# A change to a kernel

A Trainium2 kernel in Tile. Each change is traced through the code before it is run; then its result is given, and at the end why.

## The inputs

From the reference program:

~~~python
D_MODEL = 1024
BATCH = 1
SEQ = 512
DEPTH = 2
DEC_BATCH = 8
DEC_SEQ = 1
PAST_LEN = 4096
PAGE_SIZE = 128
N_EVEN = (DEPTH + 1) // 2
N_ODD = DEPTH // 2
HALF = D_MODEL // 2
GLA_H = 4
GLA_DV = HALF // GLA_H
GLA_DK = GLA_DV // 2
GLA_KW = GLA_H * GLA_DK
GLA_VW = GLA_H * GLA_DV
GLA_LR = 16
GLA_TAU = 16.0
CHUNK = 64
LRU_W = HALF
LRU_H = 8
LRU_BW = LRU_W // LRU_H
CONV_W = 4
RG_C = 8.0
S5_W = HALF
S5_GH = 16
S5_G = S5_W // S5_GH
S5_P = 64
HG_H = 4
HG_D = HALF // HG_H
HG_W = HG_H * HG_D
D_FF = ((8 * D_MODEL // 3 + 255) // 256) * 256
EVEN_SPLITS = (GLA_KW, GLA_KW, GLA_VW, GLA_VW, GLA_LR, LRU_W, LRU_W)
ODD_SPLITS = (S5_W, HG_W, HG_W, HG_W, HG_W)
EVEN_IN = sum(EVEN_SPLITS)
ODD_IN = sum(ODD_SPLITS)
EVEN_OUT = GLA_VW + LRU_W
ODD_OUT = S5_W + HG_W
ALPHA = (2.0 * DEPTH) ** 0.25
BETA = (8.0 * DEPTH) ** -0.25
LN_EPS = 1e-5
RMS_EPS = 1e-6
kernel_name = 'hybrid_gla_rglru_s5_hgrn2_step'
~~~

The reference program's inputs, by name, type and shape:

~~~text
x_prompt: float32 [1, 512, 1024]
x_sample: float32 [8, 1, 1024]
c_prompt: float32 [1, 1024]
c_sample: float32 [8, 1024]
state_gla: float32 [1, 8, 4, 64, 128]
state_rglru_conv: float32 [1, 8, 3, 512]
state_rglru_h: float32 [1, 8, 512]
state_s5_re: float32 [1, 8, 32, 64]
state_s5_im: float32 [1, 8, 32, 64]
state_hgrn: float32 [1, 8, 4, 128, 128]
ev_w_in: float32 [1, 1024, 2576]
ev_gla_w_lr: float32 [1, 16, 256]
ev_gla_b_lr: float32 [1, 256]
ev_gla_norm_g: float32 [1, 128]
ev_conv_w: float32 [1, 4, 512]
ev_conv_b: float32 [1, 512]
ev_lru_w_r: float32 [1, 8, 64, 64]
ev_lru_b_r: float32 [1, 512]
ev_lru_w_i: float32 [1, 8, 64, 64]
ev_lru_b_i: float32 [1, 512]
ev_lru_lam: float32 [1, 512]
ev_w_out: float32 [1, 1024, 1024]
od_w_in: float32 [1, 1024, 2560]
od_s5_lam_re: float32 [1, 32, 64]
od_s5_lam_im: float32 [1, 32, 64]
od_s5_log_dt: float32 [1, 32]
od_s5_b_re: float32 [1, 32, 64, 16]
od_s5_b_im: float32 [1, 32, 64, 16]
od_s5_c_re: float32 [1, 32, 16, 64]
od_s5_c_im: float32 [1, 32, 16, 64]
od_s5_d: float32 [1, 512]
od_s5_w_glu: float32 [1, 512, 512]
od_s5_b_glu: float32 [1, 512]
hg_lb_logits: float32 [2, 512]
od_hg_norm_g: float32 [1, 128]
od_w_out: float32 [1, 1024, 1024]
w_ada: float32 [2, 1024, 6144]
b_ada: float32 [2, 6144]
ln_g: float32 [2, 2, 1024]
ln_b: float32 [2, 2, 1024]
ffn_w_in: float32 [2, 1024, 5632]
ffn_w_out: float32 [2, 2816, 1024]
~~~

## The kernel

This version passes the check below. Parts that the changes do not touch are left out, as marked.

~~~python
import math
from contextlib import ExitStack, contextmanager
import concourse.bass as bass
from concourse import mybir
from concourse.masks import make_identity
F32 = mybir.dt.float32
F32R = mybir.dt.float32r
I32 = mybir.dt.int32
U8 = mybir.dt.uint8
AF = mybir.ActivationFunctionType
ALU = mybir.AluOpType
PSUM = bass.MemoryType.PSUM
DRAM = bass.MemoryType.DRAM
D = 1024
KD = 8
SEQ = 512
HP = 256
HS = 4
HN = HP + HS
DFF = 2816
KF = 22
NCH = 4
# ... lines 23 to 34 left out
def build(tc, I, O):
    nc = tc.nc
    V, S, G, T, SY = nc.vector, nc.scalar, nc.gpsimd, nc.tensor, nc.sync
    with ExitStack() as ctx:
        def pool(n, b=1, **k):
            return ctx.enter_context(tc.tile_pool(name=n, bufs=b, **k))
# ... lines 41 to 44 left out
        tmp = pool("tmp", 6)
        ps = {}
        @contextmanager
        def psum(na, nm, name):
            with tc.tile_pool(name="pA" + name, bufs=na, space=PSUM, reuse_waits="tile") as pa:
                with tc.tile_pool(name="pM" + name, bufs=nm, space=PSUM, reuse_waits="tile") as pm:
# ... lines 51 to 55 left out
        def mx():
            return ps["M"].tile([128, 512], F32, tag="mx", name="mx")
        def t2k(nm):
            return tmp.tile([128, 2, HN], F32, tag="t2k", name=nm)
        def act(out, in_, f, bias=None, scale=None):
            k = {}
            if bias is not None:
                k["bias"] = bias
            if scale is not None:
                k["scale"] = scale
            last["act"] = S.activation(out, in_, f, **k)
            if f == AF.Ln and "load" in last:
                tc.add_manual_dep(last["act"].ins, last.pop("load").ins.name, NOSYNC, reason="table order")
        last = {}
        NOSYNC = mybir.DependencyInfo(mybir.DependencyClass.NoSync, mybir.DependencyReason.DATA)
        def ln_exp_tables():
            i = S.preload_act_table_set("natural_log_exp_and_others")
            tc.add_manual_dep(i.ins, last["act"].ins.name, NOSYNC, reason="table order")
            last["load"] = i
        def tt(out, a, b, op):
            V.tensor_tensor(out=out, in0=a, in1=b, op=op)
        def add(out, a, b):
            tt(out, a, b, ALU.add)
        def sub(out, a, b):
            tt(out, a, b, ALU.subtract)
        def mul(out, a, b):
            tt(out, a, b, ALU.mult)
        def stt(out, a, s, b, op0, op1):
            V.scalar_tensor_tensor(out=out, in0=a, scalar=s, in1=b, op0=op0, op1=op1)
        def ts(out, a, s1, s2, op0, op1):
            V.tensor_scalar(out=out, in0=a, scalar1=s1, scalar2=s2, op0=op0, op1=op1)
        def ts1(out, a, s1, op0):
            V.tensor_scalar(out=out, in0=a, scalar1=s1, scalar2=None, op0=op0)
        def bc(ap, shape):
            return ap.to_broadcast(shape)
        def hv(ap):
            return ap.rearrange("p (h t) -> p h t", h=2)
# ... lines 93 to 98 left out
        kc = cst.tile([128, 4], F32, name="kc")
# ... lines 100 to 102 left out
        def transpose(out, in_, base=0):
            k = in_.shape[0]
            T.transpose(out, in_, ident[base:base + k, base:base + k])
        plan = []
        units = []
        class WS:
# ... lines 109 to 151 left out
            def ada(self):
                while self.i < len(units) and plan[units[self.i][0]][0] == "ada":
                    p_, _, r = self.take()
# ... lines 155 to 165 left out
        def mm3(acc, w, a, ks, first=True, last=True, koff=0):
# ... lines 167 to 219 left out
        hhi = big.tile([128, KD, 2, HN], F32R, name="hhi")
        hlo = big.tile([128, KD, 2, HN], F32R, name="hlo")
# ... lines 222 to 227 left out
        def vb(nm, j=0, n=1):
            return vB[:, vB_off[nm] + j:vB_off[nm] + j + n]
# ... lines 230 to 242 left out
        def split(hi, lo, src):
            S.copy(hi, src)
            sub(lo, src, hi.bitcast(F32))
        def smp8(ap):
            return ap.rearrange("p (h b) -> p h b", h=2)
# ... lines 248 to 269 left out
        m8 = cst.tile([128, 8], F32, name="m8")
        sel = cst.tile([128, 9], F32, name="sel")
        sc1 = cst.tile([128, 8, 9], F32, tag="gg", name="sc1")
        with tc.tile_pool(name="st", bufs=1, reuse_waits="tile") as st:
# ... lines 274 to 286 left out
            def loadx(f):
                cs = slice(256 * f, 256 * f + 256)
# ... lines 289 to 408 left out
            for hd in range(4):
                rw = slice(32 * hd, 32 * hd + 32)
# ... lines 411 to 523 left out
        def after_ln():
            e = ExitStack()
            e.enter_context(tc.issue_after(lnt["dve"].ins))
            e.enter_context(tc.issue_after(lnt["pool"].ins))
            return e
# ... lines 529 to 533 left out
        def gate1(l, ch):
            g = cst.tile([128, 8, 9], F32, tag="gt1", name="gt1", bufs=2)
            ts1(g, mod[l][:, ch * 8:ch * 8 + 8, :], 1.0, ALU.add)
            return g
        def unit(kind, c0, j, evac, a=h, ks=range(8)):
            w = ws.get(kind, c0, 0, j)
            acc = acc_tile()
            mm3(acc, w, a, ks)
            evac(j, acc)
            ws.ada()
        def mmh(acc, w, a, ks, hf, first=True, last=True, koff=0):
# ... lines 545 to 562 left out
        def ffn(l, mid=None):
            with psum(3, 2, f"f{l}"), tc.tile_pool(name=f"ff{l}", bufs=1, reuse_waits="tile") as fp:
# ... lines 565 to 631 left out
        def out_proj(a, ks, gt1, lnargs):
            for mp in range(3):
                for j in range(2):
                    unit("out", 256 * mp, j, lambda j, acc: evac_y(2 * mp + j, acc, gt1), a, ks)
            prep = ln_prep(*lnargs)
            w2 = []
            def mms(accs, jh):
                if jh is None:
                    w2.extend(ws.get("out", 768, 0, j) for j in range(2))
                else:
                    mmh(accs[jh[0]], w2[jh[0]], a, ks, jh[1])
            last_pair(gt1, mms)
            for hf in range(2):
                with tc.high_priority(offset=(2 - hf) * HIGH):
                    layer_norm(hf, prep)
# ... lines 647 to 668 left out
        def sc_diag(P32, nt, dk, lv, lh, rh):
            hpt = 128 // dk
            for par in range(hpt):
                r0 = par * dk
                p = mx()
                for t_ in range(nt):
                    for c in range(NCH):
                        for b in range(4):
                            cs = slice(c * 128 + 32 * b, c * 128 + 32 * b + 32)
# ... lines 678 to 683 left out
        def sc_off(P, nt, dk, lv, lh, rh):
            hpt = 128 // dk
# ... lines 686 to 688 left out
            for par in range(hpt):
                r0 = par * dk
# ... lines 691 to 703 left out
        def sc_join(P, P32, nt, dk):
            hpt = 128 // dk
# ... lines 706 to 727 left out
        def la_state(Sc, nt, dk, ktok, vtok, Tc, out_p):
            hpt = 128 // dk
            for c in range(NCH):
                pd = mx()
                for hd in range(nt * hpt):
                    t_, r0 = hd // hpt, (hd % hpt) * dk
                    T.matmul(pd[r0:r0 + dk, t_ * 128:(t_ + 1) * 128], ktok[:, c, t_, r0:r0 + dk], vtok[:, c, hd],
                             start=True, stop=True, skip_group_check=True)
                if c == 0:
                    S.copy(Sc[:, 0].rearrange("p a b -> p (a b)"), pd[:, :nt * 128])
                else:
                    for t_ in range(nt):
                        stt(Sc[:, c, t_], Sc[:, c - 1, t_], Tc[:, t_, c:c + 1], pd[:, t_ * 128:(t_ + 1) * 128],
                            ALU.mult, ALU.add)
            G.dma_start(out_p.rearrange("(t h) k v -> (h k) t v", h=hpt), Sc[:, NCH - 1])
        def la_out(hd, nt, dk, P, vtok, Sc, qhat, gn, sg, y, ys):
            hpt = 128 // dk
            t_, r0 = hd // hpt, (hd % hpt) * dk
            po = mx()
            for c in range(NCH):
                cs = slice(c * 128, (c + 1) * 128)
                T.matmul(po[:, cs], vtok[:, c, hd], P[:, hd, c], start=True, stop=(c == 0))
                if c:
                    T.matmul(po[:, cs], Sc[r0:r0 + dk, c - 1, t_], qhat[r0:r0 + dk, t_, cs], start=False, stop=True)
            sq = tmp.tile([128, 512], F32, tag="t2k", name="sqo")
            act(sq, po, AF.Square)
            pr = mx()
            T.matmul(pr, ones_rms, sq, start=True, stop=True)
            act(sq, pr, AF.Ln, bias=EPS_RMS)
            act(sq, sq, AF.Exp, scale=-0.5)
# ... lines 758 to 767 stand in the diff
            sub(vp[:, :, 8:16], v_s, vp[:, :, 0:8])
            V.tensor_copy(vp[:, :, 16:24], vp[:, :, 0:8])
            for hh in range(hpt):
                kv = kp.rearrange("p (t h) b -> p t h b", h=hpt)[:, :, hh]
                V.tensor_copy(kv[:, :, 0:8].bitcast(F32R), k_s)
                V.tensor_copy(kv[:, :, 8:16], kv[:, :, 0:8])
                sub(kv[:, :, 16:24], k_s, kv[:, :, 0:8])
# ... lines 775 to 813 stand in the diff
            mul(ys, o_s, sq)
            stt(ys, ys, gn, sg_s, ALU.mult, ALU.mult)
            return ys
        def even_mixer():
            with ExitStack() as es:
                mp_ = es.enter_context(tc.tile_pool(name="ev", bufs=1, reuse_waits="tile"))
                def m4(nm):
                    return mp_.tile([128, 2, SEQ], F32, tag="m4", name=nm, bufs=5)
                def m8t(nm):
                    return mp_.tile([128, 4, SEQ], F32, tag="m8", name=nm, bufs=3)
                def smt(nm, n):
                    return mp_.tile([128, n, 8], F32, name=nm)
                def r2(nm):
                    return mp_.tile([128, 3 + 512 + 8], F32, tag="r2", name=nm, bufs=7)
                def evac(dst, dst_s, scale=None, f=None):
                    def run(j, acc):
                        act(hv(dst[:, j]), acc[:, :, 0:HP], f or AF.Copy, scale=scale)
                        act(smp8(dst_s[:, j]), acc[:, :, HP:HN], f or AF.Copy, scale=scale)
                    return run
                wlr = tmp.tile([16, 256], F32, tag="t2k", name="wlr")
                G.dma_start(wlr, I["ev_gla_w_lr"][0])
                wrg = mp_.tile([128, 2, 4, 128], F32, name="wrg")
                G.memset(wrg, 0.0)
                for n, nm in enumerate(("ev_lru_w_r", "ev_lru_w_i")):
                    for hh in range(2):
                        G.dma_start(wrg[hh * 64:hh * 64 + 64, n, :, hh * 64:hh * 64 + 64],
                                    I[nm][0].rearrange("(m h) i j -> h i m j", h=2)[hh])
                cst_s = r2("cst_s")[0:24, 0:512]
                G.dma_start(cst_s, I["state_rglru_conv"][0].rearrange("b j c -> (b j) c"))
# ... lines 843 to 861 left out
                qs, ks_ = m4("qs"), m4("ks")
                q_s, k_s = smt("q_s", 2), smt("k_s", 2)
# ... lines 864 to 868 left out
                L = m4("L")
# ... lines 870 to 889 left out
                V.tensor_tensor_scan(out=bf, data0=rmask.rearrange("p n t -> p (n t)"),
                                     data1=L.rearrange("p a t -> p (a t)"), initial=0.0, op0=ALU.mult, op1=ALU.add)
                a_s = smt("a_s", 2)
                act(a_s, L_s, AF.Exp, scale=1.0 / 16.0)
                P = m8t("P").rearrange("p a (c t) -> p a c t", c=NCH)
# ... lines 895 to 898 left out
                v_s = smt("v_s", 4)
                ev_v = v_tok(vtok, v_s)
                qf, kf = qs.rearrange("p a t -> p (a t)"), ks_.rearrange("p a t -> p (a t)")
                def level(lv):
                    hb = 1 << lv
                    v3 = lambda t: t.rearrange("p (n two h) -> p n two h", two=2, h=hb)
                    nb = 1024 // (2 * hb)
                    X = m4("X")
                    Xf = X.rearrange("p a t -> p (a t)")
                    mid = bc(v3(bf)[:, :, 0, hb - 1:hb], [128, nb, hb])
                    sub(v3(Xf)[:, :, 1, :], v3(bf)[:, :, 1, :], mid)
                    sub(v3(Xf)[:, :, 0, :], mid, v3(bf)[:, :, 0, :])
                    act(Xf, Xf, AF.Exp, scale=1.0 / 16.0)
                    mul(v3(Xf)[:, :, 1, :], v3(Xf)[:, :, 1, :], v3(qf)[:, :, 1, :])
                    mul(v3(Xf)[:, :, 0, :], v3(Xf)[:, :, 0, :], v3(kf)[:, :, 0, :])
                    if lv < 5:
                        sc_diag(P32, 2, 64, lv, X, X)
                    else:
                        sc_off(P, 2, 64, lv, X, X)
# ... lines 918 to 960 left out
                def lru_b(m):
# ... lines 962 to 965 left out
                    for hf in range(2):
                        ts_ = slice(HP * hf, HP * hf + HP)
                        V.tensor_tensor_scan(out=yL[:, m, hf, 0:HP], data0=E[:, ts_], data1=U[:, ts_],
                                             initial=yL[:, m, 0, HP - 1:HP] if hf else 0.0, op0=ALU.mult, op1=ALU.add)
# ... lines 970 to 996 left out
                sub(khf.rearrange("p (n t) -> p n t", t=128), bc(last, [128, 8, 128]), b3)
                act(khf, khf, AF.Exp, scale=1.0 / 16.0)
                mul(khf, khf, kf)
                Tc = mp_.tile([128, 2, NCH], F32, name="Tc")
                act(Tc.rearrange("p a c -> p (a c)"), last.rearrange("p n o -> p (n o)"), AF.Exp, scale=1.0 / 16.0)
                ktok = m4("ktok").rearrange("p b (c a v) -> p (b c) a v", c=2, a=2)
                la_tok(ktok, khat, 2)
                Sc = m4("Sc").rearrange("p b (c a v) -> p (b c) a v", c=2, a=2)
                la_state(Sc, 2, 64, ktok, vtok, Tc, O[2][0, 0])
                sg = m8t("sg")
                sg_s = smt("sg_s", 4)
                for i in range(2):
                    for j in range(2):
                        unit("in", 1024 + 256 * i, j, evac(sg[:, 2 * i:2 * i + 2], sg_s[:, 2 * i:2 * i + 2], f=AF.Silu))
                p = mx()
                for m in range(4):
                    transpose(p[0:11, m * 128:(m + 1) * 128], xt[:, m])
                cvo = r2("cvo")[0:11, 0:512]
                V.tensor_copy(cvo, p[0:11])
                G.dma_start(O[4][0, 0], cvo[0:3])
                G.dma_start(O[5][0, :, 2, :], cvo[3:11])
                p = mx()
                for m in range(4):
                    transpose(p[0:9, m * 128:(m + 1) * 128], hl[:, m])
                hlo_ = r2("hlo_")[0:9, 0:512]
# ... lines 1022 to 1028 stand in the diff
                    for j in range(2):
                        unit("in", 2064 + 256 * i, j, lambda j, acc: gr(2 * i + j, acc))
                gt1 = gate1(0, 2)
                for hd in range(4):
                    split(hhi[:, hd], hlo[:, hd], yA[:, hd])
                for m in range(4):
                    split(hhi[:, 4 + m], hlo[:, 4 + m], yL[:, m])
                out_proj(h, list(range(8)), gt1, (0, 0, (0, 3, 4)))
        BATd = dr.tile([128, 32, 128], F32, name="BATd")
        CAd = dr.tile([128, 32, 128], F32, name="CAd")
        Kd = dr.tile([128, 32, 128], F32, name="Kd")
        ROTd = dr.tile([128, 2, 16, 64], F32, name="ROTd")
        s5c = cst.tile([128, 3, 16], F32, name="s5c")
        def s5_prep(sp):
            if True:
                def tl(nm, sh):
                    return sp.tile([128] + sh, F32, name=nm)
                def wt(nm, sh, parts=128):
                    return sp.tile([parts] + sh, F32, tag="W", name=nm, bufs=4)
                def kt8(nm, sh, parts=128):
                    return sp.tile([parts] + sh, F32, tag="k8", name=nm)
                pin = sp.tile([32, 3, 64], F32, name="pin")
                ld = sp.tile([32, 1], F32, name="ld")
                SY.dma_start(pin[:, 0], I["od_s5_lam_re"][0])
                SY.dma_start(pin[:, 1], I["od_s5_lam_im"][0])
                SY.dma_start(ld, I["od_s5_log_dt"].rearrange("o g -> g o"))
                V.tensor_copy(pin[:, 2], bc(ld, [32, 64]))
                pin2 = tmp.tile([32, 3, 2, 64], F32, tag="t2k", name="pin2")
# ... lines 1057 to 1093 left out
                def unit(v, n):
                    mul(t1[:, :n], v[:, 0], v[:, 0])
                    mul(t2[:, :n], v[:, 1], v[:, 1])
                    add(t1[:, :n], t1[:, :n], t2[:, :n])
                    ts(t1[:, :n], t1[:, :n], -0.5, 1.5, ALU.mult, ALU.add)
                    tt(v, v, bc(t1[:, :n].unsqueeze(1), [128, 2, n]), ALU.mult)
# ... lines 1100 to 1137 left out
                for par in range(2):
                    rw = slice(64 * par, 64 * par + 64)
# ... lines 1140 to 1146 left out
                rot = kt8("rot", [2, 16, 64])
# ... lines 1148 to 1150 left out
                L = 1
# ... lines 1152 to 1209 left out
                CS = tmp.tile([128, 32, 16], F32, tag="t2k", name="CS")
# ... lines 1211 to 1249 left out
                for ih in range(2):
# ... lines 1251 to 1254 left out
                    for ch in range(2):
                        kp = wt("kp", [16, 64])
# ... lines 1257 to 1259 left out
        def odd_mixer():
            with psum(2, 4, "o"), tc.tile_pool(name="od", bufs=1, reuse_waits="tile") as mp_:
                def m8t(nm, sh=(4, SEQ), dt=F32):
                    return mp_.tile([128] + list(sh), dt, tag="m8", name=nm, bufs=6)
                def strm(nm, sh):
                    return mp_.tile([128] + list(sh), F32, tag="strm", name=nm, bufs=2)
                def smt(nm, n):
                    return mp_.tile([128, n, 8], F32, name=nm)
                Ud = dr.tile([4, 128, 8, 64], F32, name="Ud")
                Usd = dr.tile([4, 128, 8], F32, name="Usd")
                Yd = dr.tile([4, 128, 8, 64], F32, name="Yd")
                Ysd = dr.tile([4, 128, 8], F32, name="Ysd")
                u8 = mp_.tile([128, 32, 81], F32, tag="m10", name="u8", bufs=2)
                X = mp_.tile([128, 32, 73], F32, tag="m10", name="X", bufs=2)
                u_s = smt("u_s", 4)
                ut = m8t("ut", (4, 8, 64))
                def ev_u(m, acc):
                    S.copy(ut[:, m].rearrange("p j (h n) -> p h n j", h=2),
                           acc[:, :, 0:HP].rearrange("p h (n j) -> p h n j", j=8))
                    V.tensor_copy(smp8(u_s[:, m]), acc[:, :, HP:HN])
                    SY.dma_start(Ud[m], ut[:, m])
                first_units([(lambda j=j: ws.get("in", 0, 0, j), lambda acc, j=j: ev_u(j, acc)) for j in range(2)])
                for j in range(2):
                    unit("in", 256, j, lambda j, acc: ev_u(2 + j, acc))
                    affine(last["act"], range(4 * j, 4 * j + 4))
                with after_ln():
                    G.memset(u8, 0.0)
                    G.memset(X[:, :, 0:1], 0.0)
                SY.dma_start(Usd.rearrange("m p b -> p m b"), u_s)
                for e in range(8):
                    SY.dma_start(u8[e * 16:(e + 1) * 16, :, 8:72], Ud[:, :, 7 - e, :].rearrange("m (g h) n -> h (m g) n", h=16))
                SY.dma_start(u8[0:16, :, 0:8], Usd.rearrange("m (g h) b -> h (m g) b", h=16))
# ... lines 1292 to 1297 stand in the diff
                    ts(hv(Fg[:, m]), sf[:, :, 0:HP], lbt[:, 1, m:m + 1], lbt[:, 0, m:m + 1], ALU.mult, ALU.add)
# ... lines 1299 to 1334 stand in the diff
                    for j in range(2):
                        bt = strm("bt", (6, 128))
                        SY.dma_start(bt[:, :np_], BATd[:, 2 * p0 + np_ * j:2 * p0 + np_ * (j + 1)])
                        bts.append(bt)
                    pw = [mx(), mx()]
                    for pr in range(np_):
                        for par in range(2):
                            for n in range(2):
                                T.matmul(pw[n][64 * par:64 * par + 64, pr * 72:(pr + 1) * 72],
                                         bts[(2 * pr + par) // np_][:, (2 * pr + par) % np_, 64 * n:64 * n + 64], u8[:, 2 * (p0 + pr) + par, 0:72],
                                         start=True, stop=True, skip_group_check=True)
                    wv = [t[:, :np_ * 72].rearrange("p (a b) -> p a b", b=72) for t in pw]
                    c_, s_ = rot[:, 0, p0:p0 + np_], rot[:, 1, p0:p0 + np_]
                    v0, v1 = vr[:, 0, p0:p0 + np_], vr[:, 1, p0:p0 + np_]
                    t1 = tmp.tile([128, 6, 64], F32, tag="t2k", name="rt1")[:, :np_]
                    t2 = tmp.tile([128, 6, 64], F32, tag="t2k", name="rt2")[:, :np_]
                    mul(v0, wv[0][:, :, 8:72], c_)
                    mul(t1, wv[1][:, :, 8:72], s_)
                    add(v0, v0, t1)
                    mul(v1, wv[1][:, :, 8:72], c_)
                    mul(t2, wv[0][:, :, 8:72], s_)
# ... lines 1356 to 1434 stand in the diff
                    if lv < 5:
                        sc_diag(P32, 4, 128, lv, U, F)
                    else:
                        sc_off(P, 4, 128, lv, U, F)
                    v3 = lambda t: t.rearrange("p a (n two h) -> p (a n) two h", two=2, h=1 << lv)
                    sh = [128, 4 * SEQ // (2 << lv), 1 << lv]
                    tv = v3(Fg)[:, :, :, 0]
# ... lines 1442 to 1516 stand in the diff
        ffn(1)
_INS = ['x_prompt', 'x_sample', 'c_prompt', 'c_sample', 'state_gla', 'state_rglru_conv', 'state_rglru_h',
        'state_s5_re', 'state_s5_im', 'state_hgrn', 'ev_w_in', 'ev_gla_w_lr', 'ev_gla_b_lr', 'ev_gla_norm_g',
        'ev_conv_w', 'ev_conv_b', 'ev_lru_w_r', 'ev_lru_b_r', 'ev_lru_w_i', 'ev_lru_b_i', 'ev_lru_lam', 'ev_w_out',
        'od_w_in', 'od_s5_lam_re', 'od_s5_lam_im', 'od_s5_log_dt', 'od_s5_b_re', 'od_s5_b_im', 'od_s5_c_re',
        'od_s5_c_im', 'od_s5_d', 'od_s5_w_glu', 'od_s5_b_glu', 'hg_lb_logits', 'od_hg_norm_g', 'od_w_out',
        'w_ada', 'b_ada', 'ln_g', 'ln_b', 'ffn_w_in', 'ffn_w_out']
_OUTS = [(1, 512, 1024), (8, 1, 1024), (1, 1, 4, 64, 128), (1, 8, 4, 64, 128), (1, 1, 3, 512), (1, 8, 3, 512),
         (1, 1, 512), (1, 8, 512), (1, 1, 32, 64), (1, 8, 32, 64), (1, 1, 32, 64), (1, 8, 32, 64),
         (1, 1, 4, 128, 128), (1, 8, 4, 128, 128)]
def kernel(**inputs):
# ... lines 1528 to 1537 left out
    for i, shape in enumerate(_OUTS):
        outs.append(nc.dram_tensor(f"out_{i}_dram", shape, F32, kind="ExternalOutput").ap())
# ... lines 1540 to 1543 left out
~~~

## The check

Each version is built for the chip and then run in the instruction-level simulator with its race detector on. The run must end, and the outputs must be finite and agree with the reference within bounds. A version can fail by a data race, a semaphore race, a deadlock, NaN or inf, wrong values, a read of memory that it has not written, or a refusal by the build. The simulator fills memory that was never written with NaN and refuses most reads of bytes that still belong to an earlier tile. Tile gives a tile its slot at its first write; tiles of one tag take their slots in the order in which the code first writes them, while other ready work may be reordered; a deadlock over slots is found when the kernel is built. The race detector takes semaphore waits and drains, with what follows from them, as order. Queue order serves between TensorE's matmuls and transposes, except in the row-tile case below; on another engine it does not order a compute instruction's write after an earlier compute instruction's read, whatever the distance. It also counts as data races, when nothing orders them, two engines on one PSUM bank and 32-partition quadrant, reads included; two matmuls from different row tiles of one tiling mode into one bank and quadrant; and two Pool instructions in which different Q7 cores both read or both write the same 16 partitions, the cores being counted from each operand's start partition. A wait on an engine's compute instruction covers its earlier compute instructions. Most reads of SBUF or PSUM bytes last written under another tensor's name are refused, padding included.

## Change 1, to the kernel above

~~~diff
--- before.py
+++ after.py
@@ -758,10 +758,10 @@
             stt(y[:, :, 0:HP], hv(po), gn, hv(sq), ALU.mult, ALU.mult)
             mul(y[:, :, 0:HP], y[:, :, 0:HP], hv(sg[:, hd]))
             V.tensor_copy(y[:, :, HP:HN], smp8(ys[:, hd]))
-        def la_samples(mp_, vd, nt, dk, q_s, k_s, a_s, v_s, sg_s, gn, s_in, s_out):
+        def la_samples(mp_, vds, nt, dk, q_s, k_s, a_s, v_s, s_in, s_out, res):
             hpt = 128 // dk
-            vp = mp_.tile([128, 4, 32], F32, name="vp")
-            kp = mp_.tile([128, 4, 32], F32, name="kp")
+            vp = tmp.tile([128, 4, 32], F32, tag="t2k", name="vp")
+            kp = tmp.tile([128, 4, 32], F32, tag="t2k", name="kp")
             V.memset(vp, 0.0)
             V.memset(kp, 0.0)
             V.tensor_copy(vp[:, :, 0:8].bitcast(F32R), v_s)
@@ -775,39 +775,48 @@
             pt = mx()
             transpose(pt[:, 0:128], vp.rearrange("p a b -> p (a b)"))
             transpose(pt[:, 128:256], kp.rearrange("p a b -> p (a b)"))
-            kT = tmp.tile([128, nt, 128], F32R, tag="t2k", name="kT")
-            V.tensor_copy(kT, bc(kc[:, 3:4].unsqueeze(1), [128, nt, 128]))
-            for hd in range(4):
-                t_, r0 = hd // hpt, (hd % hpt) * dk
-                V.tensor_copy(kT[32 * hd:32 * hd + 32, t_, r0:r0 + dk], pt[32 * hd:32 * hd + 32, 128 + r0:128 + r0 + dk])
+            kT = mp_.tile([128, 128], F32R, name="kT")
+            if hpt == 1:
+                V.tensor_copy(kT, pt[:, 128:256])
+            else:
+                V.tensor_copy(kT, bc(kc[:, 3:4], [128, 128]))
+                for hd in range(4):
+                    r0 = (hd % hpt) * dk
+                    V.tensor_copy(kT[32 * hd:32 * hd + 32, r0:r0 + dk], pt[32 * hd:32 * hd + 32, 128 + r0:128 + r0 + dk])
+            vT = mp_.tile([128, 128], F32, name="vT")
+            V.tensor_copy(vT, pt[:, 0:128])
             qm = mp_.tile([128, nt, 8, hpt], F32, name="qm")
             V.memset(qm, 0.0)
             for hh in range(hpt):
                 V.tensor_copy(qm[hh * dk:hh * dk + dk, :, :, hh], q_s[hh * dk:hh * dk + dk])
-            tt(vd.bitcast(F32R), bc(pt[:, 0:128].unsqueeze(1), [128, 8, 128]), bc(m8.unsqueeze(2), [128, 8, 128]), ALU.mult)
-            po = mx()
-            for t_ in range(nt):
-                for bh in range(2):
+            o_s = mp_.tile([128, 4, 8], F32, name="o_s")
+            yield
+            for bh in range(2):
+                vd = vds()
+                tt(vd.bitcast(F32R), bc(vT.unsqueeze(1), [128, 4, 128]), bc(m8[:, 4 * bh:4 * bh + 4].unsqueeze(2), [128, 4, 128]), ALU.mult)
+                for t_ in range(nt):
                     s0 = tmp.tile([128, 4, 128], F32, tag="t2k", name="s0")
                     G.dma_start(s0, s_in[4 * bh:4 * bh + 4, t_ * hpt:(t_ + 1) * hpt].rearrange("b h k v -> (h k) b v"))
                     pk = mx()
                     rw = slice(32 * hpt * t_, 32 * hpt * (t_ + 1))
-                    T.matmul(pk, kT[rw, t_], vd[rw, 4 * bh:4 * bh + 4].rearrange("p a b -> p (a b)").bitcast(F32R), start=True, stop=True,
+                    T.matmul(pk, kT[rw], vd[rw].rearrange("p a b -> p (a b)").bitcast(F32R), start=True, stop=True,
                              tile_position=(32 * hpt * t_, 0))
                     for b in range(4):
                         stt(s0[:, b], s0[:, b], a_s[:, t_, 4 * bh + b:4 * bh + b + 1], pk[:, b * 128:(b + 1) * 128],
                             ALU.mult, ALU.add)
+                    po = mx()
                     for b in range(4):
-                        col = (t_ * 8 + 4 * bh + b) * hpt
-                        T.matmul(po[:, col:col + hpt], s0[:, b], qm[:, t_, 4 * bh + b], start=True, stop=True)
+                        T.matmul(po[:, b * hpt:b * hpt + hpt], s0[:, b], qm[:, t_, 4 * bh + b], start=True, stop=True)
+                    V.tensor_copy(o_s[:, t_ * hpt:(t_ + 1) * hpt, 4 * bh:4 * bh + 4], po[:, 0:4 * hpt].rearrange("p (b h) -> p h b", h=hpt))
                     G.dma_start(s_out[4 * bh:4 * bh + 4, t_ * hpt:(t_ + 1) * hpt].rearrange("b h k v -> (h k) b v"), s0)
-            ln_exp_tables()
-            o_s = mp_.tile([128, 4, 8], F32, name="o_s")
-            V.tensor_copy(o_s.rearrange("p (t h) b -> p t b h", h=hpt), po[:, 0:32].rearrange("p (t b h) -> p t b h", t=nt, h=hpt))
+                    yield
+            res.append(o_s)
+        def la_ys(mp_, o_s, sg_s, gn):
             sq = mp_.tile([128, 4, 8], F32, name="sqs")
             act(sq, o_s, AF.Square)
             pr = mx()
             T.matmul(pr[:, 0:32], ones_rms, sq.rearrange("p a b -> p (a b)"), start=True, stop=True)
+            ln_exp_tables()
             act(sq, pr[:, 0:32].rearrange("p (a b) -> p a b", b=8), AF.Ln, bias=EPS_RMS)
             act(sq, sq, AF.Exp, scale=-0.5)
             ys = mp_.tile([128, 4, 8], F32, name="ys")
@@ -1022,7 +1031,12 @@
                 V.tensor_copy(hlo_, p[0:9])
                 G.dma_start(O[6][0], hlo_[0:1])
                 G.dma_start(O[7][0], hlo_[1:9])
-                ys = la_samples(mp_, m4("vd").rearrange("p a (b v) -> p (a b) v", b=4), 2, 64, q_s, k_s, a_s, v_s, sg_s, vb("gla_g"), I["state_gla"][0], O[3][0])
+                vd_ = m4("vd").rearrange("p a (b v) -> p a b v", b=4)
+                vds = iter((vd_[:, 0], vd_[:, 1]))
+                res = []
+                for _ in la_samples(mp_, lambda: next(vds), 2, 64, q_s, k_s, a_s, v_s, I["state_gla"][0], O[3][0], res):
+                    pass
+                ys = la_ys(mp_, res[0], sg_s, vb("gla_g"))
                 for hd in range(4):
                     la_out(hd, 2, 64, P, vtok, Sc, qhat, vb("gla_g"), sg, yA[:, hd], ys)
                 for i in range(2):
@@ -1292,6 +1306,8 @@
                 SY.dma_start(u8[112:128, :, 73:81], Usd.rearrange("m (g h) b -> h (m g) b", h=16))
                 Fg, U = m8t("Fg"), m8t("U")
                 f_s, k_s = smt("f_s", 4), smt("k_s", 4)
+                rot, vr = m8t("rot", (2, 16, 64)), m8t("vr", (2, 16, 64))
+                SY.dma_start(rot, ROTd)
                 def ev_f(m, acc):
                     sf = t2k("sf")
                     act(sf, acc[:, :, :HN], AF.Tanh, scale=0.5)
@@ -1299,36 +1315,6 @@
                     ts(smp8(f_s[:, m]), sf[:, :, HP:HN], lbt[:, 1, m:m + 1], lbt[:, 0, m:m + 1], ALU.mult, ALU.add)
                     ts(U[:, m], Fg[:, m], -1.0, 1.0, ALU.mult, ALU.add)
                     ts(k_s[:, m], f_s[:, m], -1.0, 1.0, ALU.mult, ALU.add)
-                for i in range(2):
-                    for j in range(2):
-                        unit("in", 1024 + 256 * i, j, lambda j, acc: ev_f(2 * i + j, acc))
-                with after_ln():
-                    s0l = strm("s0l", (2, 2, 64))
-                    s0d = strm("s0d", (2, 2, 2, 64))
-                    sP = mp_.tile([128, 2, 16, 8], F32, name="sP")
-                    for n, nm in enumerate(("state_s5_re", "state_s5_im")):
-                        G.dma_start(s0l[:, n], I[nm][0].rearrange("(q b) g p -> (b g) q p", q=2))
-                    for dup in range(2):
-                        V.tensor_copy(s0d[:, :, :, dup, :], s0l)
-                    for n in range(2):
-                        p = mx()
-                        for q in range(2):
-                            transpose(p[:, q * 128:(q + 1) * 128], s0d[:, n, q].rearrange("p a b -> p (a b)"))
-                        pv_ = p[:, 0:256].rearrange("p (b g) -> p g b", g=32)
-                        rw = slice(64 * n, 64 * n + 64)
-                        V.tensor_copy(X[rw, :, 65:73], pv_[rw])
-                        for par in range(2):
-                            rp = slice(64 * par, 64 * par + 64)
-                            V.tensor_copy(sP[rp, n], pv_[rp].rearrange("p (q two) b -> p q two b", two=2)[:, :, par, :])
-                Qs = m8t("Qs")
-                q_s = smt("q_s", 4)
-                def ev_q(m, acc):
-                    act(hv(Qs[:, m]), acc[:, :, 0:HP], AF.Silu)
-                    act(smp8(q_s[:, m]), acc[:, :, HP:HN], AF.Silu)
-                unit("in", 512, 0, ev_q)
-                rot = m8t("rot", (2, 16, 64))
-                SY.dma_start(rot, ROTd)
-                vr = m8t("vr", (2, 16, 64))
                 wS = mp_.tile([128, 2, 16, 8], F32, name="wS")
                 def s5_in(p0, np_):
                     bts = []
@@ -1356,79 +1342,43 @@
                     sub(v1, v1, t2)
                     for n in range(2):
                         V.tensor_copy(wS[:, n, p0:p0 + np_], wv[n][:, :, 0:8])
+                unit("in", 1024, 0, ev_f)
+                unit("in", 1024, 1, ev_f)
+                unit("in", 1280, 0, lambda j, acc: ev_f(2 + j, acc))
                 s5_in(0, 6)
+                unit("in", 1280, 1, lambda j, acc: ev_f(2 + j, acc))
+                s5_in(6, 5)
+                with after_ln():
+                    s0l = strm("s0l", (2, 2, 64))
+                    s0d = strm("s0d", (2, 2, 2, 64))
+                    sP = mp_.tile([128, 2, 16, 8], F32, name="sP")
+                    for n, nm in enumerate(("state_s5_re", "state_s5_im")):
+                        G.dma_start(s0l[:, n], I[nm][0].rearrange("(q b) g p -> (b g) q p", q=2))
+                    for dup in range(2):
+                        V.tensor_copy(s0d[:, :, :, dup, :], s0l)
+                    for n in range(2):
+                        p = mx()
+                        for q in range(2):
+                            transpose(p[:, q * 128:(q + 1) * 128], s0d[:, n, q].rearrange("p a b -> p (a b)"))
+                        pv_ = p[:, 0:256].rearrange("p (b g) -> p g b", g=32)
+                        rw = slice(64 * n, 64 * n + 64)
+                        V.tensor_copy(X[rw, :, 65:73], pv_[rw])
+                        for par in range(2):
+                            rp = slice(64 * par, 64 * par + 64)
+                            V.tensor_copy(sP[rp, n], pv_[rp].rearrange("p (q two) b -> p q two b", two=2)[:, :, par, :])
+                Qs = F = m8t("Qs")
+                q_s = smt("q_s", 4)
+                def ev_q(m, acc):
+                    act(hv(Qs[:, m]), acc[:, :, 0:HP], AF.Silu)
+                    act(smp8(q_s[:, m]), acc[:, :, HP:HN], AF.Silu)
+                unit("in", 512, 0, ev_q)
+                s5_in(11, 5)
                 unit("in", 512, 1, ev_q)
-                s5_in(6, 5)
                 unit("in", 768, 0, lambda j, acc: ev_q(2 + j, acc))
-                s5_in(11, 5)
                 unit("in", 768, 1, lambda j, acc: ev_q(2 + j, acc))
-                R8 = m8t("R8")[:, 0:2].rearrange("p a (b n) -> p (a b) n", n=64)
-                V.tensor_copy(R8, bc(s5c[:, 0].unsqueeze(2), [128, 16, 64]))
-                V.memset(R8[:, :, 0:1], 0.0)
-                for n in range(2):
-                    vf = vr[:, n].rearrange("p a b -> p (a b)")
-                    V.tensor_tensor_scan(out=vf, data0=R8.rearrange("p a b -> p (a b)"), data1=vf, initial=0.0,
-                                         op0=ALU.mult, op1=ALU.add)
-                T12 = m8t("T12", (2, 16, 64))
-                T1, T2 = T12[:, 0], T12[:, 1]
-                Xv = X.rearrange("p (q two) c -> p q two c", two=2)
-                mul(T1, vr[:, 0], rot[:, 0])
-                mul(T2, vr[:, 1], rot[:, 1])
-                for par in range(2):
-                    rw = slice(64 * par, 64 * par + 64)
-                    sub(Xv[0:64, :, par, 1:65], T1[rw], T2[rw])
-                mul(T1, vr[:, 0], rot[:, 1])
-                mul(T2, vr[:, 1], rot[:, 0])
-                for par in range(2):
-                    rw = slice(64 * par, 64 * par + 64)
-                    add(Xv[64:128, :, par, 1:65], T1[rw], T2[rw])
-                sN = mp_.tile([128, 2, 16, 8], F32, name="sN")
-                sT = tmp.tile([128, 16, 8], F32, tag="t2k", name="sT")
-                ar = bc(s5c[:, 1].unsqueeze(2), [128, 16, 8])
-                ai = bc(s5c[:, 2].unsqueeze(2), [128, 16, 8])
-                for n in range(2):
-                    mul(sN[:, n], sP[:, n], ar)
-                    add(sN[:, n], sN[:, n], wS[:, n])
-                    mul(sT, sP[:, 1 - n], ai)
-                    tt(sN[:, n], sN[:, n], sT, ALU.subtract if n == 0 else ALU.add)
-                sO = tmp.tile([128, 2, 128], F32, tag="t2k", name="sO")
-                sB = tmp.tile([128, 2, 128], F32, tag="t2k", name="sB")
-                p = mx()
-                for n in range(2):
-                    V.tensor_copy(sB[:, n].rearrange("p (b q) -> p q b", b=8), sN[:, n])
-                    transpose(p[:, n * 128:(n + 1) * 128], sB[:, n])
-                V.tensor_copy(sO.rearrange("p a b -> p (a b)"), p[:, 0:256])
-                for n in range(2):
-                    G.dma_start(O[9 + 2 * n][0].rearrange("b (q two) p -> (b q) (two p)", two=2), sO[:, n])
-                sE = mp_.tile([128, 32], F32, name="sE")
-                V.tensor_copy(sE, X[:, :, 64])
-                p = mx()
-                transpose(p[0:32, 0:128], sE)
-                sEo = tmp.tile([32, 128], F32, tag="t2k", name="sEo")
-                V.tensor_copy(sEo, p[0:32, 0:128])
-                for n in range(2):
-                    G.dma_start(O[8 + 2 * n][0, 0], sEo[:, 64 * n:64 * n + 64])
-                ysb = m8t("ysb", (32, 64))
-                ysmp = tmp.tile([16, 32, 8], F32, tag="t2k", name="ysmp")
-                def s5_out(g0, ng):
-                    kt = strm("kt", (7, 128))
-                    ct = strm("ct", (7, 128))
-                    SY.dma_start(kt[:, :ng], Kd[:, g0:g0 + ng])
-                    SY.dma_start(ct[:, :ng], CAd[:, g0:g0 + ng])
-                    p = mx()
-                    for j in range(ng):
-                        cs = slice(j * 73, (j + 1) * 73)
-                        T.matmul(p[:, cs], kt[:, j], u8[:, g0 + j, 8:81], start=True, stop=False)
-                        T.matmul(p[:, cs], ct[:, j], X[:, g0 + j], start=False, stop=True)
-                    pv_ = p[:, :ng * 73].rearrange("p (g c) -> p g c", c=73)
-                    act(ysb[:, g0:g0 + ng], pv_[:, :, 0:64], AF.Gelu_apprx_tanh)
-                    act(ysmp[:, g0:g0 + ng], pv_[0:16, :, 65:73], AF.Gelu_apprx_tanh)
-                P = m8t("P", (4, NCH, 128))
-                G.memset(P, 0.0)
                 P32 = mp_.tile([128, 16, 32], F32, name="P32")
                 G.memset(P32, 0.0)
                 sc_diag(P32, 4, 128, 5, U, Qs)
-                F = m8t("F")
                 for hd in range(4):
                     mul(F[:, hd], Qs[:, hd], Fg[:, hd])
                 def level(lv):
@@ -1442,75 +1392,133 @@
                     mul(v3(F)[:, :, 1, :], v3(F)[:, :, 1, :], bc(tv[:, :, 0].unsqueeze(2), sh))
                     mul(v3(U)[:, :, 0, :], v3(U)[:, :, 0, :], bc(tv[:, :, 1].unsqueeze(2), sh))
                     mul(tv[:, :, 0], tv[:, :, 0], tv[:, :, 1])
+                def s5_scan(c):
+                    qs = slice(8 * c, 8 * c + 8)
+                    R8 = tmp.tile([128, 8, 64], F32, tag="t2k", name="R8")
+                    V.tensor_copy(R8, bc(s5c[:, 0, qs].unsqueeze(2), [128, 8, 64]))
+                    V.memset(R8[:, :, 0:1], 0.0)
+                    for n in range(2):
+                        vf = vr[:, n, qs].rearrange("p a b -> p (a b)")
+                        V.tensor_tensor_scan(out=vf, data0=R8.rearrange("p a b -> p (a b)"), data1=vf, initial=0.0,
+                                             op0=ALU.mult, op1=ALU.add)
+                Xv = X.rearrange("p (q two) c -> p q two c", two=2)
+                def s5_rot(c, im):
+                    qs = slice(8 * c, 8 * c + 8)
+                    T1 = tmp.tile([128, 8, 64], F32, tag="t2k", name="T1")
+                    T2 = tmp.tile([128, 8, 64], F32, tag="t2k", name="T2")
+                    mul(T1, vr[:, 0, qs], rot[:, im, qs])
+                    mul(T2, vr[:, 1, qs], rot[:, 1 - im, qs])
+                    for par in range(2):
+                        rw = slice(64 * par, 64 * par + 64)
+                        tt(Xv[64 * im:64 * im + 64, qs, par, 1:65], T1[rw], T2[rw], ALU.add if im else ALU.subtract)
+                ysmp = tmp.tile([16, 32, 8], F32, tag="t2k", name="ysmp")
+                def s5_out(g0, ng):
+                    kt = strm("kt", (7, 128))
+                    ct = strm("ct", (7, 128))
+                    SY.dma_start(kt[:, :ng], Kd[:, g0:g0 + ng])
+                    SY.dma_start(ct[:, :ng], CAd[:, g0:g0 + ng])
+                    p = mx()
+                    for j in range(ng):
+                        cs = slice(j * 73, (j + 1) * 73)
+                        T.matmul(p[:, cs], kt[:, j], u8[:, g0 + j, 8:81], start=True, stop=False)
+                        T.matmul(p[:, cs], ct[:, j], X[:, g0 + j], start=False, stop=True)
+                    pv_ = p[:, :ng * 73].rearrange("p (g c) -> p g c", c=73)
+                    act(X[:, g0:g0 + ng, 1:65], pv_[:, :, 0:64], AF.Gelu_apprx_tanh)
+                    act(ysmp[:, g0:g0 + ng], pv_[0:16, :, 65:73], AF.Gelu_apprx_tanh)
                 vtok = m8t("vtok", (NCH, 4, 128))
                 v_s = smt("v_s", 4)
                 ev_i = v_tok(vtok, v_s)
                 unit("in", 1536, 0, ev_i)
                 level(0)
-                s5_out(0, 7)
-                s5_out(7, 7)
+                s5_scan(0)
+                s5_scan(1)
                 unit("in", 1536, 1, ev_i)
                 level(1)
-                s5_out(14, 6)
-                s5_out(20, 6)
-                s5_out(26, 6)
-                for i in range(8):
-                    SY.dma_start(Yd[:, :, i, :].rearrange("m (g h) n -> h (m g) n", h=16), ysb[i * 16:(i + 1) * 16])
-                SY.dma_start(Ysd.rearrange("m (g h) b -> h (m g) b", h=16), ysmp)
-                yT = m8t("yT", (4, 8, 64))
-                yTs = smt("yTs", 4)
-                SY.dma_start(yT, Yd.rearrange("m p i n -> p m i n"))
-                SY.dma_start(yTs, Ysd.rearrange("m p b -> p m b"))
+                s5_rot(0, 0)
+                s5_rot(1, 0)
                 unit("in", 1792, 0, lambda j, acc: ev_i(2 + j, acc))
                 level(2)
+                s5_rot(0, 1)
+                s5_rot(1, 1)
+                sE = mp_.tile([128, 32], F32, name="sE")
+                V.tensor_copy(sE, X[:, :, 64])
+                P = m8t("P", (4, NCH, 128))
+                G.memset(P, 0.0)
                 unit("in", 1792, 1, lambda j, acc: ev_i(2 + j, acc))
                 level(3)
+                s5_out(0, 7)
+                level(4)
+                s5_out(7, 7)
                 sg = m8t("sg")
                 sg_s = smt("sg_s", 4)
                 def ev_g(m, acc):
                     act(hv(sg[:, m]), acc[:, :, 0:HP], AF.Silu)
                     act(smp8(sg_s[:, m]), acc[:, :, HP:HN], AF.Silu)
+                res = []
+                smp_ = la_samples(mp_, lambda: mp_.tile([128, 4, 128], F32, tag="vd", name="vd"), 4, 128,
+                                  q_s, k_s, f_s, v_s, I["state_hgrn"][0], O[13][0], res)
+                next(smp_)
+                level(5)
+                s5_out(14, 6)
                 unit("in", 2048, 0, ev_g)
-                level(4)
-                unit("in", 2048, 1, ev_g)
-                level(5)
-                unit("in", 2304, 0, lambda j, acc: ev_g(2 + j, acc))
                 level(6)
                 sc_join(P, P32, 4, 128)
                 Tc = mp_.tile([128, 4, NCH], F32, name="Tc")
                 V.tensor_copy(Tc, Fg.rearrange("p a (c t) -> p a c t", t=128)[:, :, :, 0])
-                unit("in", 2304, 1, lambda j, acc: ev_g(2 + j, acc))
+                s5_out(20, 6)
+                s5_out(26, 6)
+                for i in range(8):
+                    SY.dma_start(Yd[:, :, i, :].rearrange("m (g h) n -> h (m g) n", h=16), X[i * 16:(i + 1) * 16, :, 1:65])
+                SY.dma_start(Ysd.rearrange("m (g h) b -> h (m g) b", h=16), ysmp)
                 ktok = m8t("ktok", (NCH, 4, 128))
                 la_tok(ktok, U, 4)
+                next(smp_)
+                next(smp_)
+                unit("in", 2048, 1, ev_g)
                 Sc = m8t("Sc", (NCH, 4, 128))
                 la_state(Sc, 4, 128, ktok, vtok, Tc, O[12][0, 0])
-                ys = la_samples(mp_, mp_.tile([128, 8, 128], F32, tag="m10", name="vd", bufs=2), 4, 128, q_s, k_s, f_s, v_s, sg_s, vb("hg_g"), I["state_hgrn"][0], O[13][0])
-                for hd in range(4):
+                next(smp_)
+                next(smp_)
+                unit("in", 2304, 0, lambda j, acc: ev_g(2 + j, acc))
+                for _ in smp_:
+                    pass
+                unit("in", 2304, 1, lambda j, acc: ev_g(2 + j, acc))
+                y5h = mp_.tile([128, 4, 2, HN], F32R, tag="m10", name="y5h", bufs=2)
+                y5l = mp_.tile([128, 4, 2, HN], F32R, tag="m10", name="y5l", bufs=2)
+                yTs = smt("yTs", 4)
+                SY.dma_start(yTs, Ysd.rearrange("m p b -> p m b"))
+                for m in range(4):
+                    yT = tmp.tile([128, 8, 64], F32, tag="t2k", name="yT")
+                    SY.dma_start(yT, Yd[m])
+                    yv = yT.rearrange("p i (h n) -> p h n i", h=2)
+                    dv = lambda t: t[:, m, :, 0:HP].rearrange("p h (n i) -> p h n i", i=8)
+                    S.copy(dv(y5h), yv)
+                    sub(dv(y5l), yv, dv(y5h).bitcast(F32))
+                    V.tensor_copy(y5h[:, m, :, HP:HN], smp8(yTs[:, m]))
+                    sub(y5l[:, m, :, HP:HN], smp8(yTs[:, m]), y5h[:, m, :, HP:HN].bitcast(F32))
+                bglh = mp_.tile([128, 4], F32, name="bglh")
+                ts1(bglh, vb("b_glu", 0, 4), 0.5, ALU.mult)
+                ys = la_ys(mp_, res[0], sg_s, vb("hg_g"))
+                def la(hd):
                     y32 = t2k("y32")
                     la_out(hd, 4, 128, P, vtok, Sc, F, vb("hg_g"), sg, y32, ys)
                     split(hhi[:, 4 + hd], hlo[:, 4 + hd], y32)
-                y5h = mp_.tile([128, 4, 2, HN], F32R, tag="m10", name="y5h", bufs=2)
-                y5l = mp_.tile([128, 4, 2, HN], F32R, tag="m10", name="y5l", bufs=2)
-                y5 = m8t("y5", (4, 2, HN))
-                for m in range(4):
-                    S.copy(y5[:, m, :, 0:HP].rearrange("p h (n i) -> p h n i", i=8),
-                           yT[:, m].rearrange("p i (h n) -> p h n i", h=2))
-                    V.tensor_copy(y5[:, m, :, HP:HN], smp8(yTs[:, m]))
-                    split(y5h[:, m], y5l[:, m], y5[:, m])
-                bglh = mp_.tile([128, 4], F32, name="bglh")
-                ts1(bglh, vb("b_glu", 0, 4), 0.5, ALU.mult)
-                for m in range(4):
+                def glu(m):
                     w = ws.get("glu", 0, 0, m)
                     acc = acc_tile()
                     mm3(acc, w, (lambda k: y5h[:, k], lambda k: y5l[:, k]), range(4))
                     s = t2k("sgl")
+                    yv = t2k("yv")
+                    add(yv, y5h[:, m].bitcast(F32), y5l[:, m].bitcast(F32))
                     act(s, acc[:, :, :HN], AF.Tanh, bias=bglh[:, m:m + 1], scale=0.5)
-                    ts(s, s, 0.5, 0.5, ALU.mult, ALU.add)
-                    mul(y5[:, m], y5[:, m], s)
+                    stt(s, s, 1.0, yv, ALU.add, ALU.mult)
+                    act(hhi[:, m], s, AF.Copy, scale=0.5)
+                    stt(hlo[:, m], s, 0.5, hhi[:, m].bitcast(F32), ALU.mult, ALU.subtract)
                 for m in range(4):
-                    split(y5h[:, m], y5l[:, m], y5[:, m])
-                a = (lambda k: y5h[:, k] if k < 4 else hhi[:, k], lambda k: y5l[:, k] if k < 4 else hlo[:, k])
-                out_proj(a, list(range(8)), gate1(1, 2), (1, 0, (1, 3, 4)))
+                    la(m)
+                for m in range(4):
+                    glu(m)
+                out_proj(h, list(range(8)), gate1(1, 2), (1, 0, (1, 3, 4)))
         even_mixer()
         ffn(0, s5_prep)
         odd_mixer()
~~~

### Trace

1. The hunks in order.
 - `la_samples` becomes a generator. `vp`/`kp` move to `tmp` tag `t2k`; `kT` shrinks to `[128,128]` and moves to `mp_`; `vT` is new; `vd` comes in halves of 4 samples; `po` is taken per step; `o_s` goes through `res`.
 - `la_ys` takes the norm part, with `ln_exp_tables()` after its matmul.
 - The even mixer drains the generator at once.
 - The odd mixer allocates `rot`/`vr` (tag `m8`, 6 slots) early and moves `s5_in` and the `s0l`/`s0d`/`sP` block. `Qs = F` become one tile.
 - The first S5 block (`R8`, `T12`, `sN`, `sO`, `sB`, `sE`, `sEo`, `ysb`) is removed.
 - The last hunk adds `s5_scan`, `s5_rot` and an `s5_out` that writes into `X`. It interleaves the generator, loads `yT` per m, and writes the GLU result into `hhi`/`hlo`.

2. Do the `vd` halves match `kT`? For odd, nt=4 and hpt=1. At t_=0, `rw` is 0:32, at t_=2 64:96, at t_=3 96:128. Head hd sits on rows 32·hd once `vp` and `kp` are transposed, so one 128-column `kT` holds all heads. For even, hpt=2: rows 0:64 serve t_=0, with `r0` 0 and 64 for the two heads, and the other columns come from the `kc[:, 3:4]` fill. That fill's definition is left out, but the old code used the same column for the same job. `m8[:, 4*bh:4*bh+4]` selects the right samples. Shapes agree: `vd` is 4·128 = 512 columns, one bank.

3. `po[:, b*hpt:b*hpt+hpt]` is copied through `"p (b h) -> p h b"` into `o_s[:, t_*hpt:(t_+1)*hpt, 4*bh:4*bh+4]`. For even t_=1, b=3, this reads columns 6:8 and writes heads 2,3 of sample 4bh+3. Over bh=0,1 and every t_, all 32 entries of `o_s` are written before `res.append(o_s)`. Each PSUM tile is freed by its VectorE reader.

4. Generator trips: one preparation yield, then 2·4 = 8 for odd. The calls are 1, 2, 2, and the loop drains the other four, so `res[0]` exists when `la_ys` runs. `vd` under tag `vd` with one slot: the second is written once the four matmuls of bh=0 are done, and those are issued earlier. No cycle there.

5. Can tag `m8` run out? First writes in code order: `ut`, `rot` (the DMA precedes any `ev_f`), `Fg`, `U`, `vr`, `Qs`, then `vtok` as seventh. `ut` ends at its `Ud` DMAs, so `vtok` gets a slot. `P` comes at `G.memset(P, 0.0)`, after `s5_rot(1, 1)`, so `rot` and `vr` are both finished; `sg` takes the other. `ktok` takes the slot of `Fg`, last read for `Tc`. `Sc` takes the slot of `U`, last read in `la_tok(ktok, U, 4)`. Live at the end: `F`, `vtok`, `P`, `sg`, `ktok`, `Sc`, exactly six. The deadlock suspicion fails.

6. Other tags. `strm` has two slots: two `bt` per `s5_in`, with `s0l`/`s0d` before the last `s5_in`, then `kt`/`ct` per `s5_out`, each pair ended before the next. In `m10`, `y5h` and `y5l` follow `u8` (last read in `s5_out(26, 6)`) and `X` (last read by the `Yd` DMAs), all issued earlier. In `t2k`, `ysmp` holds one slot until the `Ysd` DMA, leaving five; `vp` with `kp`, or `R8`, or `T1` with `T2` never need more.

7. Is it safe for `s5_out` to overwrite `X[:, g0:g0+ng, 1:65]`? The matmuls of those groups read `X[:, g0 + j]` before, and the activation depends on their PSUM result. Column 64 is saved by `V.tensor_copy(sE, X[:, :, 64])` before the first `s5_out`. Columns 65:73 are untouched. Tile orders the write after the copy. The values reach `Yd` complete.

8. S5 arithmetic. `s5_rot(c, 0)` forms vr0·rot0 − vr1·rot1 into partitions 0:64, and `s5_rot(c, 1)` forms vr0·rot1 + vr1·rot0 into 64:128, as before. The scan over 8 groups has `R8[:, :, 0:1]` zero, so halving it loses nothing. `Qs = F` is multiplied in place after `sc_diag(P32, 4, 128, 5, U, Qs)`, which is the last reader of the raw values.

9. GLU: `s` becomes (tanh+1)·y; `hhi` receives 0.5·s rounded to F32R, and `hlo` is 0.5·s − hhi. y is rebuilt as `y5h + y5l`. The matmuls read `y5h`, which is not overwritten. The definition of `h` is left out; its tiles `hhi`/`hlo` are passed the same way by the even mixer. Operands are all SBUF or single PSUM inputs, which is legal.

10. Who consumes what the removed block consumed? The removed lines computed `sN` from `sP`, `wS` and `s5c[:, 1]`, `s5c[:, 2]`, and ended in
 `G.dma_start(O[9 + 2 * n][0]..., sO[:, n])` and `G.dma_start(O[8 + 2 * n][0, 0], sEo[:, 64 * n:64 * n + 64])`.
 Those are outputs 8, 9, 10 and 11. In the added lines, `sE` is written and then `P = m8t(...)` follows; there is no transpose of `sE`, no `sEo`, no `sN`, no `sO`, no DMA to `O[8..11]`.

11. Could they sit in lines not shown? The odd mixer is printed whole: 1260-1291, 1298, 1335-1355 and 1435-1441 in the listing, the rest in the hunks. The last hunk claims 133 new lines, and counting it gives 133, so nothing was dropped from it. `sP`, `wS` and `sE` are local to the odd mixer and have no reader anywhere. The four S5 state outputs therefore have no writer.

12. What does that produce? `_OUTS[8..11]`, shaped (1,1,32,64) and (1,8,32,64) twice, are DRAM tensors created as `ExternalOutput`. With no DMA into them they keep their fill, and the simulator fills unwritten memory with NaN. The finite check meets NaN. No instruction reads them, so a refused read is not what happens.

13. Remaining places. `ln_exp_tables()` after the Square: its dependence is on `last["act"]`, the Square, and the following Ln pops the load, so order holds. Space: odd adds `kT`, `vT` and `vd` (512+512+2048 bytes) and drops `vp`, `kp` and `sN` (512+512+1024), and also `y5`, the largest tile of `m8`; growth is small, and the total cannot be formed.

14. Weighing: slots, PSUM and value paths that were traced hold. The certain fault, on every schedule, is that the S5 states in outputs 8 to 11 are never stored. The run should finish and then show NaN in those outputs. If the output buffers happened to start as zeros, it would be wrong values instead, which is less likely given the NaN fill.

Verdict before the run: it produces NaN or inf (chance of passing: 3 in 100).

### Result

The version produced NaN or inf.

~~~text
output 0 (1, 512, 1024): relative error 3.552e-06 (under 2e-2 is asked for); farthest at (0, 299, 672): -1.4385725259780884 for -1.4386084079742432
output 1 (8, 1, 1024): relative error 2.506e-06 (under 2e-2 is asked for); farthest at (0, 0, 1000): 0.6371206045150757 for 0.6371350288391113
output 2 (1, 1, 4, 64, 128): relative error 2.243e-06 (under 2e-2 is asked for); farthest at (0, 0, 0, 0, 127): 8.422591209411621 for 8.422682762145996
output 3 (1, 8, 4, 64, 128): relative error 5.350e-07 (under 2e-2 is asked for); farthest at (0, 1, 2, 28, 53): 1.1869134902954102 for 1.1869261264801025
output 4 (1, 1, 3, 512): relative error 4.076e-07 (under 2e-2 is asked for); farthest at (0, 0, 0, 8): -1.0207072496414185 for -1.0207090377807617
output 5 (1, 8, 3, 512): relative error 2.912e-07 (under 2e-2 is asked for); farthest at (0, 2, 2, 464): 0.7065560817718506 for 0.70655357837677
output 6 (1, 1, 512): relative error 8.219e-07 (under 2e-2 is asked for); farthest at (0, 0, 498): 13.497257232666016 for 13.497246742248535
output 7 (1, 8, 512): relative error 2.172e-07 (under 2e-2 is asked for); farthest at (0, 6, 307): 1.1603858470916748 for 1.1603840589523315
output 8 (1, 1, 32, 64): relative error nan (under 2e-2 is asked for); farthest at (0, 0, 0, 0): nan for -0.009453995153307915; 2048 of 2048 elements are not finite
output 9 (1, 8, 32, 64): relative error nan (under 2e-2 is asked for); farthest at (0, 0, 0, 0): nan for -0.005059282295405865; 16384 of 16384 elements are not finite
output 10 (1, 1, 32, 64): relative error nan (under 2e-2 is asked for); farthest at (0, 0, 0, 0): nan for -0.013717051595449448; 2048 of 2048 elements are not finite
output 11 (1, 8, 32, 64): relative error nan (under 2e-2 is asked for); farthest at (0, 0, 0, 0): nan for -0.0603785403072834; 16384 of 16384 elements are not finite
output 12 (1, 1, 4, 128, 128): relative error 2.637e-06 (under 2e-2 is asked for); farthest at (0, 0, 0, 87, 107): -0.08247266709804535 for -0.08248094469308853
[cut]
~~~

## Trying a fix

Steps 10 to 12 already found this. The message gives 2048 non-finite elements for each of outputs 8 and 10 and 16384 for each of 9 and 11, all of them. Both removed `G.dma_start` loops must return, with the arithmetic feeding them.

~~~diff
--- before.py
+++ after.py
@@ -1443,4 +1443,28 @@
                 sE = mp_.tile([128, 32], F32, name="sE")
                 V.tensor_copy(sE, X[:, :, 64])
+                p = mx()
+                transpose(p[0:32, 0:128], sE)
+                sEo = tmp.tile([32, 128], F32, tag="t2k", name="sEo")
+                V.tensor_copy(sEo, p[0:32, 0:128])
+                for n in range(2):
+                    G.dma_start(O[8 + 2 * n][0, 0], sEo[:, 64 * n:64 * n + 64])
+                sN = tmp.tile([128, 2, 16, 8], F32, tag="t2k", name="sN")
+                sT = tmp.tile([128, 16, 8], F32, tag="t2k", name="sT")
+                ar = bc(s5c[:, 1].unsqueeze(2), [128, 16, 8])
+                ai = bc(s5c[:, 2].unsqueeze(2), [128, 16, 8])
+                for n in range(2):
+                    mul(sN[:, n], sP[:, n], ar)
+                    add(sN[:, n], sN[:, n], wS[:, n])
+                    mul(sT, sP[:, 1 - n], ai)
+                    tt(sN[:, n], sN[:, n], sT, ALU.subtract if n == 0 else ALU.add)
+                sO = tmp.tile([128, 2, 128], F32, tag="t2k", name="sO")
+                sB = tmp.tile([128, 2, 128], F32, tag="t2k", name="sB")
+                p = mx()
+                for n in range(2):
+                    V.tensor_copy(sB[:, n].rearrange("p (b q) -> p q b", b=8), sN[:, n])
+                    transpose(p[:, n * 128:(n + 1) * 128], sB[:, n])
+                V.tensor_copy(sO.rearrange("p a b -> p (a b)"), p[:, 0:256])
+                for n in range(2):
+                    G.dma_start(O[9 + 2 * n][0].rearrange("b (q two) p -> (b q) (two p)", two=2), sO[:, n])
                 P = m8t("P", (4, NCH, 128))
                 G.memset(P, 0.0)
~~~

All four outputs regain full writers after `s5_rot(1, 1)`, when column 64 of `X`, `sP` and `wS` are complete. `sN` takes 1024 bytes in an existing `t2k` slot of 2080, so the pools do not grow. Five short `t2k` tiles precede the first write of `ysmp`, and two PSUM tiles are quickly evacuated; no slot cycle appears. The cut part hides output 13 and anything after it, so a second fault remains possible. Chance of passing: 90 in 100.

The patched version passed the check.

The run confirms the cause and shows that the added tiles fit; it was a simulator run, not one on a chip. The patch cures the fault and keeps the rest of change 1. It adds the stored work before the first `s5_out`, where it takes turns in `t2k` and `mx()`. As `sE`, `sP` and `wS` persist, the block could, from the code, also follow `s5_out(26, 6)`. No run tested the two store groups apart.

## Why change 1 failed

The deciding rule is that every declared output needs a writer. It comes from the code, where `kernel` declares each entry of `_OUTS` as `ExternalOutput`, and from the check's stated NaN fill. Before the change, the block after the last `s5_in` computed and stored the four states. From the code, a chip would be harmed too: nothing stores them, so the caller would get whatever the buffers held (not run).

The trace in hindsight. The forecast was right. Step 10 decided it, by listing what the removed block stored and finding no DMA to those outputs, and step 11 holds in adding that `sP`, `wS` and `sE` have no reader. The result settles step 14's doubt about zero-filled buffers. Step 2 rested on the unprinted definition of `kc[:, 3:4]` and step 9 on that of `h`; the close outputs 0, 1 and 3 support both. The pass of the patched version supports the slot paths of steps 5 and 6, with five more short tiles in `t2k`, and the value path of step 8. It also answers for output 13, which the first message did not show.

To carry over. When a change removes or reschedules a block of a kernel, list every output store in the removed lines and find, in the added or the unchanged lines, what now writes the same elements. Intermediates that are still computed but no longer read, as `sP`, `wS` and `sE` here, can point to a lost store.
